# A change to a kernel

A Trainium2 kernel in raw Bass. Each change is traced through the code before it is run; then its result is given, and at the end why.

## The inputs

From the reference program:

~~~python
D_MODEL = 1024
BATCH = 1
SEQ = 256
DEPTH = 2
HEAD_DIM = 64
MOBA_HEADS = 8
SB_HEADS = 8
MOBA_WIDTH = MOBA_HEADS * HEAD_DIM
SB_WIDTH = SB_HEADS * HEAD_DIM
ATTN_IN = 3 * (MOBA_WIDTH + SB_WIDTH)
ATTN_OUT = MOBA_WIDTH + SB_WIDTH
MOBA_BLOCK = 256
MOBA_TOPK = 3
MOBA_Q_CHUNK = 32
SB_Q_BLOCK = 128
ROPE_THETA = 500000.0
ROPE_DIMS = HEAD_DIM // 4
GDN_HEADS = 8
GDN_HEAD_DIM = 128
GDN_WIDTH = GDN_HEADS * GDN_HEAD_DIM
GDN_IN = 4 * GDN_WIDTH + 2 * GDN_HEADS
GDN_CONV = 4
GDN_CHUNK = 64
FFN_HIDDEN = -(-8 * D_MODEL // (3 * 256)) * 256
N_EVEN = (DEPTH + 1) // 2
N_ODD = DEPTH // 2
EPS = 1e-6
CTX_LEN = 256
GRID_W = 64
D_FF = 2816
N_MOD = 9
D_MIX = 1024
F_GROUPS = 4
F_GROUP_DIM = 64
F_W = F_GROUPS * F_GROUP_DIM
CONV_HEADS = 4
CONV_HEAD_DIM = 64
CONV_W = CONV_HEADS * CONV_HEAD_DIM
CONV_K = 3
MLA_HEADS = 8
QK_NOPE = 64
QK_ROPE = 32
V_DIM = 64
Q_LORA = 384
KV_LORA = 256
MLA_OUT = MLA_HEADS * V_DIM
ROPE_BASE = 10000.0
AXIS_ROPE = QK_ROPE // 2
Q_BLOCK = 128
def setup_inputs(seed=0):
    out = dict(first_inputs(seed))
    for name, value in second_inputs(seed + 1).items():
        if name != "x":
            out[name + "_2"] = value
    return out
def setup_inputs(seed=0):
    import zlib
    import numpy as np
    out = dict(_drawn_inputs(seed))
    spreads = {}
    factors = {'norm_mix_g': 2.749,
     'gdn_norm_g': 4.95,
     'ctx_2': 3.817,
     'ffn1_norm_2': 8.0,
     'mix_norm_2': 5.676,
     'q_norm_2': 38.927,
     'kv_norm_2': 41.057,
     'ffn2_norm_2': 42.153,
     'final_norm_2': 8.129}
    for name, (base, spread) in spreads.items():
        noise = np.random.default_rng([zlib.crc32(name.encode()), seed]).standard_normal(out[name].shape)
        drawn = base * np.exp(spread * noise) if base else spread * noise
        out[name] = jnp.asarray(drawn.astype(out[name].dtype))
    for name, factor in factors.items():
        out[name] = (out[name] * factor).astype(out[name].dtype)
    return out
~~~

## The kernel

This version passes the check below. Parts that the changes do not touch are left out, as marked.

~~~python
from contextlib import ExitStack
import numpy as np
import concourse.bass as bass
from concourse import mybir
F32 = mybir.dt.float32
F32R = mybir.dt.float32r
I32 = mybir.dt.int32
ACT = mybir.ActivationFunctionType
ALU = mybir.AluOpType
AX_X = mybir.AxisListType.X
P = 128
D = 1024
KD = D // P
T = 256
NT = T // P
FFN = 2816
EPS = 1e-6
NEG = -1e30
HEADS = 8
DH = 64
SCALE = DH ** -0.5
GD = 128
MLA_QK = 96
# ... lines 24 to 27 left out
RING = 4
# ... lines 29 to 35 left out
W = T + 2
# ... lines 37 to 39 left out
MIXER_STEPS = (
    dict(order=(8, 9, 10, 11, 12, 13, 0, 1, 4, 6, 2, 5, 7, 3), kv=3, kr=5, f=6, q_sums=6, kv_sums=6, q_rstd=7, kv_rstd=7,
         features=(7, 8, 9, 10), turn=8, rope=9, parts={8: (0, 2), 9: (2, 4), 10: (4, 6), 11: (6, 8), 12: (8, 10)}),
    dict(order=(8, 9, 10, 0, 1, 4, 6, 2, 5, 11, 12, 13, 7, 3), kv=9, kr=11, f=3, q_sums=6, kv_sums=12, q_rstd=7, kv_rstd=13,
         features=(7, 8), turn=12, rope=13, parts={8: (0, 2), 9: (2, 3)}, late=(3, 7)),
)
FFN_PARTS = ((0, 8), (8, 8), (16, 6))
def constants():
# ... lines 48 to 67 left out
    half = DH // 8
# ... lines 69 to 100 left out
    at, cols = {}, []
# ... lines 102 to 120 left out
class Linear:
    def __init__(self, kind, weight, kt, n, tokens, row0=0, offsets=None, stride=BODY * P, loads=None, **more):
        self.kind, self.weight, self.kt, self.n, self.tokens = kind, weight, kt, n, tokens
        self.row0, self.offsets, self.stride, self.loads = row0, offsets, stride, loads
        self.more = more
        if loads is None and offsets is None:
            self.offsets = [k * P for k in range(BODY)]
    def pieces(self, j):
        if self.loads is not None:
            return self.loads[j]
        return [(0, j // BODY * self.stride + self.offsets[j % BODY], P)]
    def columns(self, j):
        return P if self.loads is None else max(a + n for a, _, n in self.loads[j])
def plan():
    st = [("setup",), ("modulation", "first", 0, FIRST_UNITS)]
    def ffn(w_in, w_out, layer, tokens, norm, half=None, feeds=None, early=None):
        for n, (f0, nf) in enumerate(FFN_PARTS):
            cols = [f0 * P, FFN + f0 * P, (f0 + 1) * P, FFN + (f0 + 1) * P]
# ... lines 139 to 141 left out
    st += [("norm", "mod", ("mix", 0), T),
           Linear("project", ("attn_w_in", 0), KD, 24, T),
           ("attention",),
           Linear("residual", ("attn_w_out", 0), KD, KD, T, source="h", gate=("mix", 0), last=True, first=True, feeds=(("ffn", 0), 1, 1)),
# ... lines 146 to 154 stand in the diff
    ffn("ffn_w_in", "ffn_w_out", 1, T, ("ffn", 1), half=1)
    st.append(("norm", "replace", None, T))
    f, cb, cc, cx, q, kv, kr = 0, 256, 512, 768, 1024, 1408, 1664
    cols = [f, f + P, cb, cb + P, cc, cc + P, cx, cx + P, q, q + P, q + 2 * P, kv, kv + P]
    loads = [[(0, a, P)] for a in cols] + [[(32 * r, kr, 32) for r in range(4)]]
    for layer in range(2):
# ... lines 161 to 163 left out
        order = MIXER_STEPS[layer]["order"]
# ... lines 165 to 187 left out
def hosted_units(stages):
    pairs, sums, order = {}, {}, {}
    for unit0, count, first, last in HOSTS:
# ... lines 191 to 204 left out
def number(stages):
# ... lines 206 to 208 left out
    for i, s in enumerate(stages):
        if isinstance(s, Linear):
# ... lines 211 to 217 left out
            for j in range(s.n):
                slot = (g + j) % RING
# ... lines 220 to 268 left out
def build(nc, dram, out, stages):
# ... lines 270 to 273 left out
    with ExitStack() as stack:
# ... lines 275 to 315 left out
        normed = at("normed", 41.5, [P, 4, W])
# ... lines 317 to 336 left out
        gates = at("gates", 35, [P, 8, 2, HEADS])
# ... lines 338 to 365 left out
        qh = at("qh", 0, [P, HEADS, 2 * T])
# ... lines 367 to 372 left out
        ps = stack.enter_context(nc.psum_tensor("ps", [P, 8, 2 * T], F32))
# ... lines 374 to 379 left out
        def const(name, k=None):
            a, n = const_at[name]
            return consts[:, a:a + n] if k is None else consts[:, a + k * T:a + (k + 1) * T]
# ... lines 383 to 400 left out
        s_tile = sem("tile_multiplied")
        s_evac = sem("tile_result_taken")
# ... lines 403 to 422 left out
        def event(name):
            if name not in done:
                done[name] = sem(name)
            return done[name]
# ... lines 427 to 432 left out
        def cols(c):
            return slice(c * T, (c + 1) * T)
# ... lines 435 to 456 left out
        def blk(j, n=1):
            return proj[:, j * T:(j + n) * T]
# ... lines 459 to 654 left out
        def attention_gpsimd(pool, st):
            pool.wait_ge(s_rope, 2)
            for j in range(8):
                pool.wait_ge(event("rotated"), j // 2 + 1)
                nc.gpsimd.tensor_tensor(blk(j), blk(j), rope[:, 0, :], ALU.mult).then_inc(event("rope_cos_part"), 1)
            for u in range(8, 16):
# ... lines 661 to 663 left out
                nc.gpsimd.tensor_tensor(scn[:, u % 2], sc[:, u % 2], const("invalid"), ALU.add).then_inc(event("sb_masked"), 1)
        def head_t(kind, h, c=None):
            b = blk(8 * kind + h)
            return b if c is None else b[:, c * P:(c + 1) * P]
        def delta_tensor(pe, st):
            mm, tr = nc.tensor.matmul, nc.tensor.transpose
# ... lines 670 to 678 stand in the diff
                    h, c = 2 * gr + m // 2, m % 2
                    mm(ps[:, 4 * s + 2, m * P:(m + 1) * P], head_t(1, h, c), head_t(1, h, c), start=True, stop=True)
                    last = mm(ps[:, 4 * s + 3, m * P:(m + 1) * P], head_t(1, h, c), head_t(0, h, c), start=True, stop=True)
                last.then_inc(event("group_products"), 1)
            def merge(G, level, s):
                n = (G * 7 + level) * 2 + s
                pe.wait_ge(event("merge_masked"), n + 1)
                if level == 0:
                    pe.wait_ge(event("group_prepared"), 2 * G + 2)
# ... lines 688 to 768 left out
        def qk_r(j):
            return qk_first[:, j] if j < 6 else qk_last[:, j - 6]
        def delta_step_tensor(pe, lin, t):
            mm = nc.tensor.matmul
            if lin.kind == "delta_in" and t >= 5 and t % 2 and t < 20:
                j = (t - 5) // 2
                if j == 0:
                    pe.wait_ge(s_mod, units_before(lin))
                pe.wait_ge(event("qk_squared"), j + 1)
# ... lines 778 to 789 stand in the diff
                mm(ps[:, 6, T + 16:T + 32], ones, g, start=True, stop=True).then_inc(event("g_summed"), 1)
        def delta_squares(pool, lin):
            for j in range(8):
# ... lines 793 to 795 left out
                nc.gpsimd.tensor_tensor(sq[:, j % 2], blk(2 * j, 2), blk(2 * j, 2), ALU.mult).then_inc(event("qk_squared"), 1)
        def delta_step_scalar(act, lin, t):
            A = nc.scalar.activation
            if lin.kind == "delta_in":
                if t >= 6 and t % 2 == 0 and t <= 20:
                    j = (t - 6) // 2
# ... lines 802 to 855 stand in the diff
                for s, gr in ((0, 2 * G), (1, 2 * G + 1)):
                    act.wait_ge(event("decay_logs"), gr + 1)
                    A(q_g[:, s], ps[:, 4 * s, :].rearrange("p (i c n) -> p i c n", i=2, c=2)[:, :, 1, :], ACT.Exp)
                    A(d_e[s], d_c[s], ACT.Exp).then_inc(event("decays"), 1)
                for level in range(1, 7):
                    for s in range(2):
                        n = (G * 7 + level) * 2 + s
                        act.wait_ge(event("merge_bx"), n + 1)
                        if level == 1 and s == 0:
                            act.wait_ge(event("group_prepared"), 2 * G + 2)
                        nc.scalar.copy(inv_t[:, s], ps[:, s, :].rearrange("p (m n) -> p m n", m=4)).then_inc(event("merge_bx_copied"), 1)
                    for s in range(2):
# ... lines 868 to 873 stand in the diff
                    act.wait_ge(event("delta_out"), gr + 1)
                    A(o_sq[:, s], ps[:, 4 * s, :], ACT.Square).then_inc(event("delta_squared"), 1)
                for s, gr in groups:
                    act.wait_ge(event("delta_sums"), gr + 1)
                    last = A(rstd_of(s), ps[:, 4 * s + 1, :], ACT.Ln, scale=1.0 / GD, bias=const("eps"))
                link(act, last, "act")
                for s, gr in groups:
                    A(rstd_of(s), rstd_of(s), ACT.Exp, scale=-0.5).then_inc(event("delta_rstd"), 1)
                for s, gr in groups:
                    act.wait_ge(event("delta_gated"), gr + 1)
# ... lines 884 to 890 stand in the diff
            link(dve, V.tensor_scalar(gates[:, 5], gates[:, 4], -1.0, None, ALU.mult), "dve")
            def gate_rows(gr, s):
                for m in range(4):
                    h, c = 2 * gr + m // 2, m % 2
                    V.tensor_scalar(d_a[s][:, m], const("upto"), gates[:, 6, c, h:h + 1], None, ALU.mult)
# ... lines 896 to 954 left out
            def gated(gr, s):
# ... lines 956 to 959 left out
                V.tensor_tensor(o_sq[:, s], o_sq[:, s], blk(24 + 2 * gr, 2), ALU.mult).then_inc(event("delta_gated"), 1)
            def gated_lo(gr, s):
                dve.wait_ge(event("delta_hi"), gr + 1)
                V.tensor_tensor(h_one[0][1][:, 2 * gr:2 * gr + 2, 0:T], o_sq[:, s].rearrange("p (b n) -> p b n", b=2),
                                h_one[0][0][:, 2 * gr:2 * gr + 2, 0:T].bitcast(F32), ALU.subtract).then_inc(s_h, 2)
            for G in range(2):
                if G:
                    dve.wait_ge(s_h, st[1] + 4)
# ... lines 968 to 976 stand in the diff
                    if step is second_rhs:
                        wide_columns(dve, 2 + G)
        def delta_gpsimd(pool, st):
            for G in range(2):
                for level in range(7):
                    for s in range(2):
                        n = (G * 7 + level) * 2 + s
                        pool.wait_ge(event("group_prepared"), 2 * G + 2)
                        if level:
                            pool.wait_ge(event("merge_bx" if level > 1 else "merged"), n - 1)
                        nc.gpsimd.tensor_tensor(inv_m[:, s], inv_l[:, s], spread(const(f"merge{level}"), 4), ALU.mult).then_inc(event("merge_masked"), 1)
# ... lines 988 to 993 left out
        def mixer_step_tensor(pe, lin, t):
            mm = nc.tensor.matmul
            layer = lin.weight[1]
            at_, n_s, g0 = MIXER_STEPS[layer], 2 - layer, lin.g0 - lin.more["first"]
# ... lines 998 to 1003 left out
            if t in at_["features"]:
                i = at_["features"].index(t)
                f, c = i % 2, i // 2
                pe.wait_ge(s_evac, g0 + at_["f"] + f + 1)
# ... lines 1008 to 1013 left out
            if t == at_["turn"]:
                pe.wait_ge(s_evac, g0 + at_["kr"] + 1)
                pe.wait_ge(event("latent_rstd"), 2 * layer + 1)
                mm(ps[:, 7, 0:T], const("swap2"), proj2[:, 13, 0:T], start=True, stop=True).then_inc(event("k_rotated"), 1)
            if t == 12:
# ... lines 1019 to 1026 stand in the diff
            mm = nc.tensor.matmul
            pe.wait_ge(event("fourier_copied"), 4 * layer + 2 * (2 - layer))
            for k in range(NT):
                mm(ps[:, 4 + i, 0:T], fm[:, i, k, 0:P], const("dft_cos", k), start=(k == 0), stop=False)
                last = mm(ps[:, 4 + i, 0:T], fm[:, i, k, P:T], const("dft_sin", k), start=False, stop=(k == NT - 1))
# ... lines 1032 to 1035 left out
        def mixer_step_scalar(act, lin, t):
            layer = lin.weight[1]
            at_, n_s, g0 = MIXER_STEPS[layer], 2 - layer, lin.g0 - lin.more["first"]
# ... lines 1039 to 1065 left out
        def mixer_scalar(act, st):
            layer, n_s = st[1], 2 - st[1]
            hi = mixed_rows(st)[0]
# ... lines 1069 to 1108 left out
            nc.vector.tensor_tensor(y, y, proj2[:, 2 + f, 0:(2 - layer) * T], ALU.mult).then_inc(event("conv_mixed"), 1)
        def mixer_step_vector(dve, lin, t):
            V = nc.vector
            layer = lin.weight[1]
            at_, n_s, g0 = MIXER_STEPS[layer], 2 - layer, lin.g0 - lin.more["first"]
# ... lines 1114 to 1134 left out
                V.tensor_tensor(proj2[:, 13, 0:T], proj2[:, 13, 0:T], tmp2[:], ALU.add).then_inc(event("k_roped"), 1)
# ... lines 1136 to 1144 left out
        def mixer_vector(dve, st):
            V = nc.vector
            layer, n_s = st[1], 2 - st[1]
            hi, lo = mixed_rows(st)
            dve.wait_ge(s_evac, tiles_before(st))
# ... lines 1150 to 1155 left out
            dve.wait_ge(event("conv_mixed"), 2 * layer + 2)
            def conv_lo(f):
                dve.wait_ge(event("conv_hi"), 2 * layer + f + 1)
                return V.tensor_tensor(lo[:, 2 + f, 0:n_s * T], cv[:, f, 0:n_s * T], hi[:, 2 + f, 0:n_s * T].bitcast(F32), ALU.subtract)
            conv_lo(0)
            for i in range(2 * n_s):
                dve.wait_ge(event("mixed_hi"), 4 * layer + i + 1)
                V.tensor_tensor(lo[:, i % 2, cols(i // 2)], ps[:, 4 + i, 0:T], hi[:, i % 2, cols(i // 2)].bitcast(F32), ALU.subtract)
            conv_lo(1).then_inc(s_h, 4 * n_s)
        def mla_units(st):
            units = [(h, 0, 0, 2 * T) for h in range(HEADS)]
            return units + ([(h, T, T, T) for h in range(HEADS)] if st[1] == 0 else [])
        def mla_base(st):
            return 0 if st[1] == 0 else 16
        def rotate_query(pe, lin, h):
            L = lin.weight[1]
            pe.wait_ge(s_evac, lin.g0 + h + 1)
            if h >= 2:
                pe.wait_ge(event("q_roped"), 8 * L + h - 1)
            nc.tensor.matmul(ps[:, 6 + h % 2, 0:T], const("swap2")[0:MLA_QK], qh[0:MLA_QK, h, 0:T], start=True, stop=True).then_inc(event("q_rotated"), 1)
        def turn_values(pe, lin, h):
            L = lin.weight[1]
            pe.wait_ge(s_evac, lin.g0 + h + 1)
            if h >= 2:
                pe.wait_ge(event("v_tok2_written"), 8 * L + h - 1)
# ... lines 1181 to 1183 left out
        def values_taken(act, L, h):
            act.wait_ge(event("v2_turned"), 8 * L + h + 1)
            v = ps[:, 4 + h % 2, :].rearrange("p (t n) -> p t n", t=4)[:, :, DH:P]
            nc.scalar.copy(v_tok2[:, :, h * DH:(h + 1) * DH], v).then_inc(event("v_tok2_written"), 1)
# ... lines 1188 to 1196 left out
        def mla_tensor(pe, st):
            mm, tr = nc.tensor.matmul, nc.tensor.transpose
            units, b0, L = mla_units(st), mla_base(st), mixer_base(st)
# ... lines 1200 to 1247 left out
        def mla_scalar(act, st):
            units, b0, L = mla_units(st), mla_base(st), mixer_base(st)
# ... lines 1250 to 1252 left out
            def exps(i):
                _, _, _, nk = units[i]
                act.wait_ge(event("mla_max"), b0 + i + 1)
                for t in range(NT):
                    last = nc.scalar.activation(p2[:, i % 2, t, 0:nk], ps[:, 2 * (i % 2) + t, 0:nk], ACT.Exp, scale=MLA_SCALE,
                                                bias=stat2[:, i, 2 + t:3 + t], accum_out=stat2[:, i, 4 + t:5 + t])
# ... lines 1259 to 1270 left out
        def mla_vector(dve, st):
            V = nc.vector
            units, b0, L = mla_units(st), mla_base(st), mixer_base(st)
# ... lines 1274 to 1306 left out
        def _(sp):
# ... lines 1308 to 1321 left out
            def load(lin, j):
                g = lin.g0 + j
                slot = g % RING
# ... lines 1325 to 1394 left out
        def _(pe):
            mm, tr = nc.tensor.matmul, nc.tensor.transpose
            def tile(lin, j, h_waits):
                g = lin.g0 + j
                slot = g % RING
# ... lines 1400 to 1403 left out
                hi, lo = {"h": (h_hi, h_lo), "a": (a_hi, a_lo), "lat": (lat_hi, lat_lo)}[src]
# ... lines 1405 to 1407 left out
                half = lin.more.get("half")
# ... lines 1409 to 1411 left out
                elif src == "h" and n == T and lin.kind != "mixer_in":
                    hi, lo = h_one[0]
# ... lines 1414 to 1422 left out
            def early_tiles(lin, norm):
                at_ = norm[4]
                parts = range(lin.tokens // T)
                hi, lo = (early_hi, early_lo) if lin.more["early"] == "a" else h_both
                sums_after = 1 if lin.tokens == 2 * T else 3
                pe.wait_ge(s_mod, units_before(lin))
                for k in range(KD):
                    pe.wait_ge(event("early_rows"), at_["early"] + k + 1)
                    for j in range(EARLY):
                        g = lin.g0 + j
                        slot = g % RING
# ... lines 1434 to 1477 left out
            def linear(lin):
                w = waits(lin)
                prev = stages[next(n for n, s in enumerate(stages) if s is lin) - 1]
                sums_after = SUMS_AFTER if not isinstance(prev, Linear) and prev[:2] == ("norm", "scaled") else None
                first = EARLY if lin.more.get("early") else 0
                if first:
                    early_tiles(lin, prev)
                for j in range(first, lin.n):
# ... lines 1486 to 1492 stand in the diff
                    if lin.kind == "query" and j >= 2:
                        rotate_query(pe, lin, j - 2)
                    if lin.kind == "key_value":
                        if j < 2:
                            rotate_query(pe, stages[stages.index(lin) - 1], HEADS - 2 + j)
# ... lines 1498 to 1550 left out
        def after_scaled_norm(lin):
            prev = stages[next(n for n, s in enumerate(stages) if s is lin) - 1]
            return not isinstance(prev, Linear) and prev[0] == "norm" and prev[1] in ("scaled", "both")
# ... lines 1554 to 1563 left out
        def norm_parts(norm, lin):
            if norm[1] == "both" and lin.tokens == T:
                return [(k, c) for c in streams(norm[3]) for k in range(KD)]
# ... lines 1567 to 1572 stand in the diff
        def _(act):
            A = nc.scalar.activation
            def split(lin, j):
                g, slot = split_slot(lin, j)
                n = lin.kt * P
                act.wait_ge(s_raw[slot], 16 * lin.dmas[j])
                if g >= RING:
                    act.wait_ge(s_tile, g - RING + 1)
                nc.scalar.copy(w_hi[:, slot, 0:n], raw[:, slot, 0:n]).then_inc(s_hi, 1)
            def convolved(lin, j):
                act.wait_ge(event("conv_done"), j + 1)
                A(proj[:, j * T:(j + 1) * T], y_conv[:, j % 2], ACT.Silu).then_inc(s_silu, 1)
            def epilogue(lin, j):
                g, slot = split_slot(lin, j)
                n = lin.tokens
                half = lin.more.get("half")
                if lin.kind == "swiglu":
# ... lines 1590 to 1595 left out
                    elif j % 2 == 0 and half is not None:
                        act.wait_ge(s_evac, g + 1)
                        z = normed[:, j % 4]
                        A(silu_g[:, (j // 2) % 2, 0:T], z[:, 0:T], ACT.Silu, bias=z[:, T:T + 1]).then_inc(s_silu, 1)
                    elif j % 2 == 0:
                        act.wait_ge(s_tile, g + 1)
                        A(silu_g[:, (j // 2) % 2, 0:n], ps[:, slot, 0:n], ACT.Silu).then_inc(s_silu, 1)
                    else:
                        if half is not None:
                            act.wait_ge(event("hidden_made"), lin.made0 + j // 2 + 1)
                        elif lin.more["early"] and j < EARLY:
                            act.wait_ge(event("first_hidden_made"), lin.firsts0 + 1)
                        else:
# ... lines 1609 to 1614 stand in the diff
                elif lin.kind == "delta_in":
                    act.wait_ge(s_evac, g + 1)
                    z = normed[:, j % 4]
                    link(act, A(z_conv[:, j % 2], z[:, 0:T], ACT.Identity, bias=z[:, T:T + 1]), "act")
                    col = vec_at["gdn_conv_w"] + 24 * 3 + j
                    A(y_conv[:, j % 2], z_conv[:, j % 2], ACT.Copy, scale=vec[:, col:col + 1]).then_inc(event("conv_begun"), 1)
# ... lines 1621 to 1624 left out
                elif lin.kind == "residual" and lin.more["last"]:
                    act.wait_ge(s_evac, g + 1)
                    if lin.more["feeds"]:
                        for c in range(lin.more["feeds"][2]):
                            hi, _ = scaled_place(lin.more["feeds"], c)
                            A(hi[:, j, 0:T], x[:, j, cols(c)], ACT.Identity, scale=coef[:, c, 0, j:j + 1]).then_inc(event("scaled_hi"), 1)
                    A(sq[:, j % 2, 0:n], x[:, j, 0:n], ACT.Square).then_inc(s_sq, 1)
            for st in stages:
# ... lines 1633 to 1642 stand in the diff
                        if st.kind == "key_value" and j >= 3:
                            values_taken(act, st.weight[1], j - 3)
                        norm, late = late_parts(st, j)
                        for m in late:
# ... lines 1647 to 1649 left out
                            A(h_hi[:, k, cols(c)], tmp[:, i % 4], ACT.Identity, bias=coef[:, c, 1, k:k + 1]).then_inc(s_nhi, 1)
                        if st.g0 + j == 20:
                            act.wait_ge(s_ang, 1)
                            A(rope[:, 1, :], ang[:, 0, :], ACT.Sin).then_inc(s_rope, 1)
# ... lines 1654 to 1685 left out
                elif st[0] == "norm":
# ... lines 1687 to 1696 left out
                    if mode in ("mod", "both"):
                        i = a0["subs"]
                        nxt = stages[stages.index(st) + 1]
                        in_place = mode == "both" and nxt.more["early"] == "h"
                        for k, c in norm_parts(st, nxt)[:parts_at_once(st, nxt)]:
# ... lines 1702 to 1706 left out
                                A(normed_rows(st)[0][:, k, cols(c)], tmp[:, i % 4], ACT.Identity, bias=coef[:, c, 1, k:k + 1]).then_inc(s_nhi, 1)
# ... lines 1708 to 1711 left out
                    if mode == "replace":
                        for k in range(KD):
                            act.wait_ge(event("middle_normed"), k + 1)
                            if k >= 2:
                                act.wait_ge(event("middle_added"), k - 1)
                            A(sq[:, k % 2, 0:T], x[:, k, 0:T], ACT.Square).then_inc(s_sq, 1)
# ... lines 1718 to 1724 stand in the diff
                    mla_scalar(act, st)
        @block.vector
        def _(dve):
            V = nc.vector
            def split(lin, j):
                g, slot = split_slot(lin, j)
                n = lin.kt * P
                dve.wait_ge(s_hi, g + 1)
                V.tensor_tensor(w_lo[:, slot, 0:n], raw[:, slot, 0:n], w_hi[:, slot, 0:n].bitcast(F32), ALU.subtract).then_inc(s_lo, 1)
# ... lines 1734 to 1788 left out
            def epilogue(lin, j):
                g, slot = split_slot(lin, j)
# ... lines 1791 to 1793 left out
                half = lin.more.get("half")
                if lin.more.get("early") and j < EARLY:
# ... lines 1796 to 1808 left out
                    elif j % 2:
                        dve.wait_ge(s_evac, g + 1)
# ... lines 1811 to 1816 left out
                if half is not None:
                    pair = j // 2
                    if kind == "swiglu" and j % 2 == 0 and j:
# ... lines 1820 to 1827 stand in the diff
                        dve.wait_ge(s_silu, lin.silu0 + pair + 1)
                        V.scalar_tensor_tensor(out=a_f[:, pair % 2, 0:T], in0=z[:, 0:T], scalar=z[:, T:T + 1], in1=silu_g[:, pair % 2, 0:T],
# ... lines 1830 to 1838 stand in the diff
                        if j == lin.n - 1:
                            conv_taps(lin, j)
                    return
                if kind == "swiglu":
# ... lines 1843 to 1845 left out
                    if j % 2:
                        dve.wait_ge(s_tile, g + 1)
                        dve.wait_ge(s_silu, lin.silu0 + pair + 1)
                        V.tensor_tensor(a_f[:, pair % 2, 0:n], silu_g[:, pair % 2, 0:n], bank, ALU.mult).then_inc(s_evac, 1 if lin.more["early"] and pair == 1 else 2)
# ... lines 1850 to 1857 stand in the diff
                    for c in streams(n):
                        last = V.scalar_tensor_tensor(out=x[:, j, cols(c)], in0=ps[:, slot, cols(c)], scalar=coef[:, c, 2, j:j + 1],
                                                      in1=x[:, j, cols(c)], op0=ALU.mult, op1=ALU.add)
# ... lines 1861 to 1868 stand in the diff
                n = lin.tokens
                dve.wait_ge(s_sq, lin.sq0 + k + 1)
# ... lines 1871 to 1880 left out
            def norm_factors(name, layer, c):
                stack_, gain, i, _ = NORMS[name]
                dve.wait_ge(s_mod, 2 * (MOD1 * layer + i + 2) if stack_ == "first" else SECOND + 2 * (MOD2 * layer + i + 2))
                m, bias = modulation(stack_, layer, i + 1, c)
                V.tensor_tensor(coef[:, c, 3], m, bias, ALU.add)
                m, bias = modulation(stack_, layer, i, c)
# ... lines 1887 to 1890 left out
            def shift_columns(lin):
                which, to, n = lin.more["feeds"]
                V.memset(rstd_2[:, :, T:W], 1.0)
                for c in range(2 if to in ("h", "a") else 1):
                    norm_factors(*which, c)
                    if c < n:
                        wide = coef[:, c, 1].unsqueeze(2).to_broadcast([P, KD, 2])
                        hi, lo = (t[:, :, T:W] for t in scaled_place(lin.more["feeds"], c))
                        link(dve, V.tensor_copy(hi, wide), "dve")
                        V.tensor_tensor(lo, wide, hi.bitcast(F32), ALU.subtract)
            def scaled_lo(lin, j):
                _, to, n = lin.more["feeds"]
                for c in range(n):
                    dve.wait_ge(event("scaled_hi"), lin.scaled0 + n * j + c + 1)
                    hi, lo = (t[:, j, 0:T] for t in scaled_place(lin.more["feeds"], c))
# ... lines 1906 to 1921 left out
            def gates_of(lin):
# ... lines 1923 to 1925 left out
                for c in streams(lin.tokens):
                    m, bias = modulation(stack_, layer, i + 2, c)
# ... lines 1928 to 1939 left out
            for st in stages:
                if isinstance(st, Linear):
# ... lines 1942 to 1945 left out
                    feeds = squared and st.more["feeds"]
                    if feeds:
# ... lines 1948 to 1954 stand in the diff
                        for unit, k in pairs_at.get(st.g0 + j, ()):
# ... lines 1956 to 1962 stand in the diff
                        if st.kind == "query" and j >= 3:
                            query_roped(dve, st.weight[1], j - 3)
                        if st.kind == "key_value" and j < 3:
                            query_roped(dve, st.weight[1], HEADS - 3 + j)
# ... lines 1967 to 1992 left out
                elif st[0] == "norm":
# ... lines 1994 to 1997 left out
                    nxt = stages[stages.index(st) + 1] if mode != "final" else None
# ... lines 1999 to 2016 left out
                    elif mode == "replace":
                        g = vec_at["final_norm_g"]
                        def add(k):
# ... lines 2020 to 2035 left out
                    else:
# ... lines 2037 to 2040 left out
                        for half in range(2):
                            dve.wait_ge(s_outT, half + 1)
                            for t in range(2):
                                last = V.tensor_copy(y_out[:, t, half * 512:(half + 1) * 512], ps[:, 2 * half + t, :])
                            last.then_inc(s_outc, 1)
# ... lines 2046 to 2052 stand in the diff
                    mla_vector(dve, st)
_INS = ["x", "c", "positions", "ada_w", "ada_b", "norm_mix_g", "norm_ffn_g", "attn_w_in", "attn_w_out", "gdn_w_in",
# ... lines 2055 to 2070 left out
~~~

## The check

Each version is built for the chip and then run in the instruction-level simulator with its race detector on. The run must end, and the outputs must be finite and agree with the reference within bounds. A version can fail by a data race, a semaphore race, a deadlock, NaN or inf, wrong values, a read of memory that it has not written, or a refusal by the build. The simulator fills memory that was never written with NaN and refuses most reads of bytes that still belong to an earlier tile.

## Change 1, to the kernel above

~~~diff
--- before.py
+++ after.py
@@ -146,9 +146,9 @@
            ("norm", "scaled", ("ffn", 0), T)]
     ffn("ffn_w_in", "ffn_w_out", 0, T, ("ffn", 0), half=1, feeds=(("mix", 1), 0, 1))
     st += [("norm", "scaled", ("mix", 1), T),
+           Linear("delta_ab", ("gdn_w_in", 0), KD, 1, T, half=0, loads=[[(0, 4 * D + 16 - P, P)]]),
            Linear("delta_in", ("gdn_w_in", 0), KD, 24, T, half=0),
-           Linear("delta_gate", ("gdn_w_in", 0), KD, 9, T, half=0,
-                  loads=[[(0, 4 * D + 16 - P, P)]] + [[(0, 3 * D + P * j, P)] for j in range(8)]),
+           Linear("delta_gate", ("gdn_w_in", 0), KD, 8, T, half=0, loads=[[(0, 3 * D + P * j, P)] for j in range(8)]),
            ("delta",),
            Linear("residual", ("gdn_w_out", 0), KD, KD, T, source="h", gate=("mix", 1), last=True, first=True, feeds=(("ffn", 1), 1, 1)),
            ("norm", "scaled", ("ffn", 1), T)]
@@ -670,9 +670,9 @@
             pe.wait_ge(s_evac, tiles_before(st))
             pe.wait_ge(s_mod, units_before(st))
             pe.wait_ge(event("gate_exps"), 1)
-            pe.wait_ge(event("qk_normed"), 8)
             def prepare(gr, s):
                 pe.wait_ge(event("gate_rows_in"), gr + 1)
+                pe.wait_ge(event("qk_normed"), 2 * gr + 2)
                 mm(ps[:, 4 * s, :], ones, d_a[s].rearrange("p m n -> p (m n)"), start=True, stop=True)
                 mm(ps[:, 4 * s + 1, :], ones, d_b[s].rearrange("p m n -> p (m n)"), start=True, stop=True)
                 for m in range(4):
@@ -778,12 +778,12 @@
                 if j >= 2:
                     pe.wait_ge(event("qk_sums_taken"), j - 1)
                 mm(ps[:, 4 + j % 2, :], ones, sq[:, j % 2], start=True, stop=True).then_inc(event("qk_sums"), 1)
-            if lin.kind == "delta_gate" and t == 1:
+            if lin.kind == "delta_in" and t == 1:
                 pe.wait_ge(event("gate_blocks"), 1)
                 for k in range(NT):
                     last = nc.tensor.transpose(ps[:, 6, k * P:(k + 1) * P], proj[:, 32 * T + k * P:32 * T + (k + 1) * P], ident)
                 last.then_inc(event("ab_turned"), 1)
-            if lin.kind == "delta_gate" and t == 7:
+            if lin.kind == "delta_gate" and t == 2:
                 pe.wait_ge(event("g_ready"), 1)
                 g = gates[:, 6].rearrange("p c h -> p (c h)")
                 mm(ps[:, 6, T:T + 16], const("upto"), g, start=True, stop=True)
@@ -802,54 +802,61 @@
                     act.wait_ge(event("qk_sums"), j + 1)
                     nc.scalar.copy(qk_r(j), ps[:, 4 + j % 2, :]).then_inc(event("qk_sums_taken"), 1)
                 return
-            logs = {0: (0, 3), 1: (3, 6), 2: (6, 8)}
-            roots = {3: (0, 2), 4: (2, 5), 5: (5, 8)}
-            for j in range(*logs.get(t, (0, 0))):
-                act.wait_ge(event("qk_sums_taken"), j + 1)
-                A(qk_r(j), qk_r(j), ACT.Ln, bias=const("eps")).then_inc(event("qk_logs"), 1)
-            if t == 3:
+            if lin.kind == "delta_ab":
+                return
+            order = (0, 4, 1, 5, 2, 6, 3, 7)
+            if t == 0:
                 act.wait_ge(event("ab_copied"), 1)
                 link(act, A(gates[:, 2], gates[:, 0], ACT.Abs), "act")
                 A(gates[:, 2], gates[:, 2], ACT.Exp, scale=-1.0).then_inc(event("gate_powers"), 1)
+                A(gates[:, 3], gates[:, 1], ACT.Exp, scale=-1.0).then_inc(event("beta_powers"), 1)
                 A(gates[:, 4, 0], heads_c[:, 0], ACT.Exp)
-            for j in range(*roots.get(t, (0, 0))):
-                act.wait_ge(event("qk_logs"), j + 1)
-                A(qk_r(j), qk_r(j), ACT.Exp, scale=-0.5).then_inc(event("qk_rstd"), 1)
-            if t == 6:
+            if t == 1:
                 act.wait_ge(event("gate_powers"), 1)
                 A(gates[:, 2], gates[:, 2], ACT.Ln, bias=1.0).then_inc(event("gate_logs"), 1)
-                A(gates[:, 3], gates[:, 1], ACT.Sigmoid).then_inc(event("beta_ready"), 1)
+            for j in order[slice(*{1: (0, 3), 2: (3, 6), 3: (6, 8)}.get(t, (0, 0)))]:
+                act.wait_ge(event("qk_sums_taken"), j + 1)
+                A(qk_r(j), qk_r(j), ACT.Ln, bias=const("eps")).then_inc(event("qk_logs"), 1)
+            if t == 4:
+                act.wait_ge(event("g_cumulated"), 1)
+                A(gates[:, 2], gates[:, 1], ACT.Exp)
+                A(gates[:, 4], gates[:, 0], ACT.Exp).then_inc(event("gate_exps"), 1)
+            for i in range(*{4: (0, 2), 5: (2, 4), 6: (4, 6), 7: (6, 8)}.get(t, (0, 0))):
+                act.wait_ge(event("qk_logs"), i + 1)
+                A(qk_r(order[i]), qk_r(order[i]), ACT.Exp, scale=-0.5).then_inc(event("qk_rstd"), 1)
+        def qk_normed(dve, i):
+            j = (0, 4, 1, 5, 2, 6, 3, 7)[i]
+            dve.wait_ge(event("qk_rstd"), i + 1)
+            nc.vector.scalar_tensor_tensor(out=blk(2 * j, 2), in0=blk(2 * j, 2), scalar=GD ** -0.5 if j < 4 else 1.0, in1=qk_r(j),
+                                           op0=ALU.mult, op1=ALU.mult).then_inc(event("qk_normed"), 1)
         def delta_step_vector(dve, lin, t):
             V = nc.vector
-            if lin.kind != "delta_gate":
-                return
-            if t == 2:
+            if lin.kind == "delta_in" and t == 2:
                 dve.wait_ge(event("ab_turned"), 1)
                 for k in range(NT):
                     V.tensor_tensor(gates[:, 0, k], ps[:, 6, k * P + P - 16:k * P + P - 8], heads_c[:, 1], ALU.add)
                     last = V.tensor_copy(gates[:, 1, k], ps[:, 6, k * P + P - 8:(k + 1) * P])
                 last.then_inc(event("ab_copied"), 1)
-            for j in range(*{4: (0, 2), 5: (2, 5), 6: (5, 8)}.get(t, (0, 0))):
-                dve.wait_ge(event("qk_rstd"), j + 1)
-                V.scalar_tensor_tensor(out=blk(2 * j, 2), in0=blk(2 * j, 2), scalar=GD ** -0.5 if j < 4 else 1.0, in1=qk_r(j),
-                                       op0=ALU.mult, op1=ALU.mult).then_inc(event("qk_normed"), 1)
-            if t == 7:
+            if lin.kind == "delta_gate" and t == 2:
                 dve.wait_ge(event("gate_logs"), 1)
-                dve.wait_ge(event("beta_ready"), 1)
+                dve.wait_ge(event("beta_powers"), 1)
+                V.tensor_scalar(gates[:, 3], gates[:, 3], 1.0, None, ALU.add).then_inc(event("beta_sums"), 1)
                 link(dve, V.scalar_tensor_tensor(out=gates[:, 5], in0=gates[:, 0], scalar=0.0, in1=gates[:, 2], op0=ALU.max, op1=ALU.add), "dve")
                 for k in range(NT):
                     last = V.scalar_tensor_tensor(out=gates[:, 6, k], in0=gates[:, 5, k], scalar=-1.0, in1=gates[:, 4, 0], op0=ALU.mult, op1=ALU.mult)
                 last.then_inc(event("g_ready"), 1)
-            if t == 8:
+                dve.wait_ge(event("beta_sums"), 1)
+                V.reciprocal(gates[:, 3], gates[:, 3]).then_inc(event("beta_ready"), 1)
+            if lin.kind == "delta_gate" and t == 3:
                 flat = lambda n: gates[:, n].rearrange("p c h -> p (c h)")
                 dve.wait_ge(event("g_summed"), 1)
                 link(dve, V.tensor_copy(flat(0), ps[:, 6, T:T + 16]), "dve")
                 V.tensor_tensor(flat(1), ps[:, 6, T + 16:T + 32], flat(0), ALU.subtract).then_inc(event("g_cumulated"), 1)
-        def delta_scalar(act, st):
+            if lin.kind == "delta_gate" and 5 <= t < 8:
+                for i in range(2 * t - 10, 2 * t - 8):
+                    qk_normed(dve, i)
+        def delta_scalar(act, st, split):
             A = nc.scalar.activation
-            act.wait_ge(event("g_cumulated"), 1)
-            A(gates[:, 2], gates[:, 1], ACT.Exp)
-            A(gates[:, 4], gates[:, 0], ACT.Exp).then_inc(event("gate_exps"), 1)
             act.wait_ge(event("gate_blocks"), 9)
             A(blk(24, 8), blk(24, 8), ACT.Silu).then_inc(event("z_gated"), 1)
             for G in range(2):
@@ -868,6 +875,8 @@
                         if level > 1:
                             act.wait_ge(event("inverse_turned"), (G * 5 + level - 2) * 2 + s + 1)
                             nc.scalar.copy(inv_y[:, s], ps[:, 4 + s, :].rearrange("p (m n) -> p m n", m=4)).then_inc(event("inverse_turned_copied"), 1)
+                    if G == 0 and level < 5:
+                        split(stages[stages.index(st) + 1], level - 1)
                 groups = ((0, 2 * G), (1, 2 * G + 1))
                 wide_copied(act, 2 + G)
                 for s, gr in groups:
@@ -884,7 +893,7 @@
                     nc.scalar.copy(h_one[0][0][:, 2 * gr:2 * gr + 2, 0:T], o_sq[:, s].rearrange("p (b n) -> p b n", b=2)).then_inc(event("delta_hi"), 1)
         def rstd_of(s):
             return o_r[:, 2 * s:2 * s + 2].rearrange("p a n -> p (a n)")
-        def delta_vector(dve, st):
+        def delta_vector(dve, st, split):
             V = nc.vector
             dve.wait_ge(event("beta_ready"), 1)
             dve.wait_ge(event("gate_exps"), 1)
@@ -968,9 +977,15 @@
                 for step in (gate_rows, decay_logs, prepared):
                     for s in range(2):
                         step(2 * G + s, s)
+                    if G == 0 and step is gate_rows:
+                        for i in range(6, 8):
+                            qk_normed(dve, i)
+                        dve.wait_ge(event("qk_normed"), 8)
                 for level in range(7):
                     for s in range(2):
                         merged(G, level, s)
+                    if G == 0 and 2 <= level < 5:
+                        split(stages[stages.index(st) + 1], level - 2)
                 for step in (first_rhs, first_copied, state_copied, second_rhs, second_copied, gated, gated_lo):
                     for s in range(2):
                         step(2 * G + s, s)
@@ -1019,8 +1034,9 @@
                 for i in range(n_s):
                     fourier_tokens(pe, layer, i)
             if t == 13:
-                pe.wait_ge(event("latent_rstd"), 2 * layer + 2)
-                pe.wait_ge(event("k_roped"), layer + 1)
+                if layer == 0:
+                    pe.wait_ge(event("latent_rstd"), 2)
+                    pe.wait_ge(event("k_roped"), 1)
                 for i in range(n_s, 2 * n_s):
                     fourier_tokens(pe, layer, i)
         def fourier_tokens(pe, layer, i):
@@ -1486,7 +1502,7 @@
                     tile(lin, j, w if j == first else None)
                     if j == sums_after:
                         norm_sums(T, prev[4]["ssq"])
-                    if lin.kind in ("delta_in", "delta_gate"):
+                    if lin.kind in ("delta_in", "delta_gate", "delta_ab"):
                         delta_step_tensor(pe, lin, j)
                     if lin.kind == "mixer_in":
                         mixer_step_tensor(pe, lin, lin.more["first"] + j)
@@ -1567,6 +1583,8 @@
             return [(k, c) for k in range(KD) for c in streams(norm[3])]
         def tile_of(g):
             return tiles[g] if g < len(tiles) else None
+        def held(lin, nxt):
+            return lin.kind == "delta_gate" and nxt[0] is not lin
         def split_slot(lin, j):
             return lin.g0 + j, (lin.g0 + j) % RING
         @block.scalar
@@ -1609,6 +1627,11 @@
                             act.wait_ge(s_evac, g + 1)
                         a0 = hidden_column(n)
                         nc.scalar.copy(a_hi[:, j // 2, a0:a0 + n], a_f[:, (j // 2) % 2, 0:n]).then_inc(s_ahi, 1)
+                elif lin.kind == "query":
+                    act.wait_ge(s_evac, lin.g0)
+                    act.wait_ge(event("conv_mixed"), 2 * lin.weight[1] + 2)
+                    act.wait_ge(s_tile, g + 1)
+                    nc.scalar.copy(qh[0:MLA_QK, j, 0:n], ps[0:MLA_QK, slot, 0:n]).then_inc(s_evac, 1)
                 elif lin.kind == "project":
                     act.wait_ge(s_tile, g + 1)
                     nc.scalar.copy(proj[:, j * T:(j + 1) * T], ps[:, slot, 0:n]).then_inc(s_evac, 1)
@@ -1633,10 +1656,10 @@
                 if isinstance(st, Linear):
                     for j in range(st.n):
                         nxt = tile_of(st.g0 + j + AHEAD + 1)
-                        if nxt:
+                        if nxt and not held(st, nxt):
                             split(*nxt)
                         epilogue(st, j)
-                        if st.kind in ("delta_in", "delta_gate"):
+                        if st.kind in ("delta_in", "delta_gate", "delta_ab"):
                             delta_step_scalar(act, st, j)
                         if st.kind == "mixer_in":
                             mixer_step_scalar(act, st, st.more["first"] + j)
@@ -1718,7 +1741,7 @@
                 elif st[0] == "attention":
                     attention_scalar(act, st)
                 elif st[0] == "delta":
-                    delta_scalar(act, st)
+                    delta_scalar(act, st, split)
                 elif st[0] == "mixer":
                     mixer_scalar(act, st)
                 elif st[0] == "mla":
@@ -1820,8 +1843,10 @@
                         hidden_lo(lin, pair - 1)
                     dve.wait_ge(s_tile, g + 1)
                     if kind == "delta_gate" and j >= 4:
-                        dve.wait_ge(event("gate_blocks"), j - 3)
-                    z = normed[:, j % 4]
+                        dve.wait_ge(event("gate_blocks"), j - 2)
+                    if kind == "delta_in" and j == 3:
+                        dve.wait_ge(event("gate_blocks"), 1)
+                    z = normed[:, 3 if kind == "delta_ab" else j % 4]
                     V.tensor_tensor(z, ps[:, slot, 0:W], rstd_2[:, 0], ALU.mult).then_inc(s_evac, 1)
                     if kind == "swiglu" and j % 2:
                         dve.wait_ge(s_evac, g + 1)
@@ -1830,9 +1855,9 @@
                                                op0=ALU.add, op1=ALU.mult).then_inc(event("hidden_made"), 1)
                         if j == lin.n - 1:
                             hidden_lo(lin, pair)
-                    if kind == "delta_gate":
+                    if kind in ("delta_ab", "delta_gate"):
                         dve.wait_ge(s_evac, g + 1)
-                        V.tensor_scalar(blk(23 + j if j else 32), z[:, 0:T], z[:, T:T + 1], None, ALU.add).then_inc(event("gate_blocks"), 1)
+                        V.tensor_scalar(blk(32 if kind == "delta_ab" else 24 + j), z[:, 0:T], z[:, T:T + 1], None, ALU.add).then_inc(event("gate_blocks"), 1)
                     if kind == "delta_in":
                         if j:
                             conv_taps(lin, j - 1)
@@ -1850,8 +1875,10 @@
                         if j == lin.n - 1:
                             hidden_lo(lin, pair)
                     return
-                if kind == "project":
+                if kind in ("project", "query"):
                     return
+                if kind == "key_value":
+                    dve.wait_ge(s_evac, lin.g0)
                 dve.wait_ge(s_tile, g + 1)
                 if kind == "residual":
                     which, layer = lin.more["gate"]
@@ -1861,8 +1888,6 @@
                     last.then_inc(s_evac, 1)
                 elif kind == "mixer_in":
                     V.tensor_copy(proj2[:, mixer_block(lin, j), 0:n], bank).then_inc(s_evac, 1)
-                elif kind == "query":
-                    V.tensor_copy(qh[0:MLA_QK, j, 0:n], ps[0:MLA_QK, slot, 0:n]).then_inc(s_evac, 1)
                 elif kind == "key_value":
                     V.tensor_copy(kv[:, j, 0:n], bank).then_inc(s_evac, 1)
             def squares(lin, k):
@@ -1948,7 +1973,7 @@
                         shift_columns(st)
                     for j in range(st.n):
                         nxt = tile_of(st.g0 + j + AHEAD)
-                        if nxt and not (j == 0 and after_scaled_norm(st)):
+                        if nxt and not (j == 0 and after_scaled_norm(st)) and not held(st, nxt):
                             split(*nxt)
                         if st.g0 + j - 1 in sum_at:
                             ada_sum(sum_at[st.g0 + j - 1])
@@ -1956,7 +1981,7 @@
                             ada_rows(unit, k)
                         if st.g0 + j == 16:
                             angles()
-                        if st.kind in ("delta_in", "delta_gate"):
+                        if st.kind in ("delta_in", "delta_gate", "delta_ab"):
                             delta_step_vector(dve, st, j)
                         if st.kind == "mixer_in":
                             mixer_step_vector(dve, st, st.more["first"] + j)
@@ -2046,7 +2071,7 @@
                 elif st[0] == "attention":
                     attention_vector(dve, st)
                 elif st[0] == "delta":
-                    delta_vector(dve, st)
+                    delta_vector(dve, st, split)
                 elif st[0] == "mixer":
                     mixer_vector(dve, st)
                 elif st[0] == "mla":
~~~

### Trace

1. The hunks, in order.
 - The plan moves the gate/beta tile from `delta_gate` into a one-tile `delta_ab` before `delta_in`.
 - PE `prepare` waits on `qk_normed` at `2 * gr + 2`.
 - The PE transpose into bank 6 moves to `delta_in` t=1, and the cumulative sums to `delta_gate` t=2.
 - The ScalarE and VectorE gate steps are rescheduled. Sigmoid becomes Exp, add and reciprocal on `gates[:, 3]`.
 - Weight splits of the following residual move inside the delta stage.
 - The last two query/key normalisations follow `gate_rows`.
 - Layer 1 loses two PE waits at t=13.
 - Query evacuation into `qh` moves from VectorE to ScalarE, with ordering waits on `s_evac` and `conv_mixed`.
 - `held` suppresses the early residual splits.
 - `normed` slots and `gate_blocks` counts are adjusted.

2. Tile totals. Before: 24 + 9 = 33. After: 1 + 24 + 8 = 33, so later `g0` values and ring slots keep their numbers. `loads` for `delta_ab` has one entry and for `delta_gate` eight. Block 32 is written for `delta_ab`, and blocks 24 to 31 by `24 + j`. The total of `gate_blocks` stays 9, which is what `delta_scalar` awaits.

3. Do the norm sums survive a one-tile stage? `linear` selects `SUMS_AFTER` only if the previous stage is the scaled norm, and calls `norm_sums` when `j == sums_after`. `delta_ab` now has that predecessor and only j=0. `delta_in` has a Linear predecessor, so its value is None. A value of 0 issues the sums; a larger value never does, and `rstd_2` would not be ready for the `delta_ab` evacuation. The definition of `SUMS_AFTER` is left out, so this stays an open risk.

4. Slots of `normed`. `delta_ab` uses slot 3. `delta_in` j=0,1,2 use 0,1,2, and j=3 waits for `gate_blocks` 1, the block-32 write that reads slot 3. `delta_gate` j=4 reuses slot 0 of j=0, whose block is increment 2, and waits for j-2 = 2. At j=7 the wait is 5, and j=3 produced increment 5. These counts are exact.

5. Gate chain. PE after `delta_in` tile 1 waits for `gate_blocks` 1, then fills bank 6, columns 0 to 255. VectorE at t=2 waits for `ab_turned` and copies. ScalarE at `delta_gate` t=0 waits for `ab_copied`, and Ln at t=1 gives `gate_logs`. VectorE at t=2 gives `g_ready`. PE after tile 2 waits for it, and VectorE at t=3 waits for `g_summed`. ScalarE at t=4 waits for `g_cumulated`. No wait points to a later step of its own producer, so no cycle appears.

6. Hazards on `gates`. Row 3 is read for the add after `beta_powers`, and the reciprocal waits for `beta_sums`, so the in-place VectorE pair is ordered. The Trainium skill's Vector page says same-engine read-after-write needs such a wait. Row 1 is overwritten after that `beta_powers` wait, so the ScalarE read has ended. Row 2 is rewritten by ScalarE after `g_cumulated`, later than the VectorE read that made row 5. Row 4 was read before `g_ready`. 1/(1+exp(-b)) equals the sigmoid, and only an extreme logit would overflow.

7. Query/key normalisation. ScalarE takes Ln for three, three and two entries at t=1,2,3, and Exp for two each at t=4 to 7, all through `order`. VectorE handles i=0,1 at t=5, 2,3 at t=6 and 4,5 at t=7, then 6,7 in `delta_vector`. At t=5 it needs `qk_rstd` 2, produced at t=4. `prepare(0)` waits for 2: j=0 and 4 are q blocks 0,1 and k blocks 8,9, exactly heads 0,1. `prepare(1)` waits for 4, covering heads 2,3. `prepare(3)` waits for 8.

8. Can `gate_rows` overwrite reciprocal roots 3 and 7 before i=6,7 read them? `gate_rows` writes `d_a` and its companions first. The addresses of `d_a`, `d_b`, `qk_first` and `qk_last` are left out, so an overlap cannot be shown. VectorE then waits for `qk_normed` 8 before later steps that may read normalised queries.

9. Held splits. ScalarE would have taken AHEAD + 1 residual tiles early and VectorE AHEAD. Inside delta, ScalarE takes j=0..3 at levels 1..4, and VectorE j=0..2 at levels 2..4. This fits AHEAD=3 beside `RING = 4`. VectorE then takes j=3 at residual j=0, while ScalarE takes j=4. VectorE split 0 needs `s_hi` from ScalarE after level 1, earlier in the merge chain. ScalarE split j=3 waits only for the last `delta_gate` multiplication. The `s_hi` numbering remains consecutive and these waits close.

10. `after_scaled_norm` now applies to `delta_ab`, skipping the same third-ahead tile at j=0. `delta_in` j=0 takes the following one, so the printed loops show no duplicate.

11. Layer 1 at t=13. `n_s` is 1, so the loop has i=1 and writes bank 5. `k_rotated` uses bank 7. The removed waits protect layer 0's banks 6 and 7. The bank of the latent sums is left out; the kept layer-0 waits fit bank 6, but that is not proof.

12. Mixed engines on `s_evac`. ScalarE waits for `lin.g0` before the first query increment, so every VectorE increment has landed. VectorE waits for key/value's `lin.g0` before adding, so all eight query increments have landed. During each stage only one engine increments. PE `rotate_query(h)` waits for `lin.g0+h+1`, so its `qh` read follows the ScalarE copy. The PSUM-to-SBUF copy is legal on ScalarE. The `conv_mixed` wait restores an ordering that VectorE queue order had given only behind VectorE's own wait on `conv_mixed` in `mixer_vector`; whether it covers every earlier tenant of `qh` is not printed.

13. Weighing. The printed counts, slots and cross-engine orders close. The riskiest new access is the ScalarE write of `qh`, closed as far as visible by `act.wait_ge(s_evac, lin.g0)` and the `conv_mixed` wait. The strongest remaining risk is a hang if `SUMS_AFTER` is not 0, followed by an address overlap at `gate_rows`. Neither follows from a printed line, so the forecast is a pass with reserve.

Verdict before the run: it passes the check (chance of passing: 57 in 100).

### Result

The version failed with a data race.

~~~text
PsumBankConflict: PSUM bank conflict (core 0): PE WRITE(ps) and the earlier DVE READ(ps) both use PSUM bank 6, partitions 0-31, and nothing orders them: the earlier instruction is DVE instruction #1657 and engine PE is only synchronized with DVE instructions through #1653.
Prior Instruction I-25224 : DVE TensorTensor wait:S[mixed_hi]>=3 out=[dt.float32r@h_lo_set+256:[[4128, 128], [1, 256]]] in=[dt.float32@ps_set+3072:[[4096, 128], [1, 256]], dt.float32@h_hi_set+256:[[4128, 128], [1, 256]]] op=AluOpType.subtract 
Current Instruction I-10862 :  PE Matmult wait:S[tile_result_taken]>=292 out=[dt.float32@ps_set+3072:[[4096, 128], [1, 256]]] in=[dt.float32@qh_102_set:[[4096, 96], [1, 256]], dt.float32@consts_set+2691:[[4611, 96], [1, 128]]] start_tensor_calc=True stop_tensor_calc=True tile_size=(128, 128) tile_position=(0, 0)  update:S[q_rotated]++1
~~~

## Trying a fix

PE writes `ps` at 3072 = 6 * 512, bank 6, in `rotate_query` for h = 0: `qh` carries no offset and the wait is `tile_result_taken` >= 292. The earlier DVE subtract waits for `mixed_hi` >= 3 and writes `h_lo_set+256`: layer 0, i = 2 in `mixer_vector`, also reading bank 6. Before the change VectorE evacuated queries after `mixer_vector`, so `s_evac` carried that order. Moving the copy to ScalarE set the fault off: its waits, `s_evac` at `lin.g0` and `conv_mixed`, precede these subtracts. DVE #1653 is likely the last `conv_mixed` multiply, four before #1657. Bank 7, i = 3 against h = 1, has the same slip. A repair must count the subtracts and make PE wait before its first rotation; PE is the engine that reuses the banks.

~~~diff
--- before.py
+++ after.py
@@ -1177,5 +1177,5 @@
             for i in range(2 * n_s):
                 dve.wait_ge(event("mixed_hi"), 4 * layer + i + 1)
-                V.tensor_tensor(lo[:, i % 2, cols(i // 2)], ps[:, 4 + i, 0:T], hi[:, i % 2, cols(i // 2)].bitcast(F32), ALU.subtract)
+                V.tensor_tensor(lo[:, i % 2, cols(i // 2)], ps[:, 4 + i, 0:T], hi[:, i % 2, cols(i // 2)].bitcast(F32), ALU.subtract).then_inc(event("mixed_lo"), 1)
             conv_lo(1).then_inc(s_h, 4 * n_s)
         def mla_units(st):
@@ -1186,4 +1186,6 @@
         def rotate_query(pe, lin, h):
             L = lin.weight[1]
+            if h == 0:
+                pe.wait_ge(event("mixed_lo"), 4 * L + 2 * (2 - L))
             pe.wait_ge(s_evac, lin.g0 + h + 1)
             if h >= 2:
~~~

Layer 0 adds four `mixed_lo` increments and layer 1 two, so the waits for 4 and 6 are exact. PE queue order carries the wait at h = 0 to later rotations, covering banks 6 and 7. The subtracts need only mixer work issued before the queries, as VectorE evacuation once did, so no cycle appears. One more semaphore is used. A left-out tenant of `qh`, or another reader that relied on VectorE order, could still fail. Chance of passing: 80 in 100.

The patched version passed the check.

The run confirms that the added order cures the conflict and that no second fault shows; the patched version was not run on a chip. All of the change stays; only the overlap of the first rotation, and of the PE work queued behind it, with the subtracts goes. "A repair must count the subtracts" is too strong: one increment on the loop's last subtract, awaited by PE before the first rotation or by ScalarE before the first query copy, would do. Layer 1's subtracts use banks 4 and 5, so its wait is extra order there.

## Why change 1 failed

The deciding rule is that two engines may not use one PSUM bank and quadrant unless something orders them. The Trainium skill's PSUM page gives it, and the simulator enforces it. A chip can be harmed too: an overlap raises `PSUM_COLLISION` with wrong reads, and an early PE write replaces the values that the subtract reads from `ps`.

The trace in hindsight. Step 12 went wrong. It says that "PE `rotate_query(h)` waits for `lin.g0+h+1`, so its `qh` read follows the ScalarE copy", and checks only that SBUF operand. It never examines the matmul's output, `ps[:, 6 + h % 2, 0:T]`. It also says the `conv_mixed` wait "restores an ordering that VectorE queue order had given", without asking which VectorE instructions follow that event.

The printed `mixer_vector` answers this: `dve.wait_ge(event("conv_mixed"), 2 * layer + 2)` stands before the loop that reads `ps[:, 4 + i, 0:T]`. Step 13 then named the ScalarE write of `qh` as the riskiest access and closed it, while the uncovered access was on PE. Its sentence "The printed counts, slots and cross-engine orders close" is therefore false as to the orders: the open one can be read from the printed lines.

The hang feared in step 3 and the overlap feared in step 8 lie in code that the patched version leaves unchanged, and that version passed. The waits removed in step 11 also stay removed there. In step 9, "waits only for the last `delta_gate` multiplication" leaves out the wait on `s_raw[slot]` in the same `split`; the failure did not turn on it.

To carry over. When an instruction moves to another engine while keeping its semaphore, list every wait on that semaphore. For each, check which of the old engine's earlier reads and writes the wait used to cover through queue order, and whether what the waiting engine does next touches the same PSUM bank and quadrant or the same bytes.
